# A change to a kernel

A Trainium2 kernel in Tile. Each change is traced through the code before it is run; then its result is given, and at the end why.

## The inputs

From the reference program:

~~~python
D_MODEL = 1024
BATCH = 1
SEQ = 512
DEPTH = 2
CHUNK = 64
GDN_HEADS = 8
GDN_DK = 128
GDN_DV = 128
GDN_CONV = 4
GDN_QK = GDN_HEADS * GDN_DK
GDN_V = GDN_HEADS * GDN_DV
GDN_IN = 2 * GDN_QK + 2 * GDN_V + 2 * GDN_HEADS
GDN_DT_MIN = 1e-3
GDN_DT_MAX = 1e-1
S5_GROUP = 16
S5_GROUPS = D_MODEL // S5_GROUP
S5_STATE = 64
S5_DT_MIN = 1e-3
S5_DT_MAX = 1e-1
D_FF = 11 * D_MODEL // 4
N_EXPERTS = 8
TOP_K = 2
D_FF_EXPERT = D_FF // 2
N_EVEN = (DEPTH + 1) // 2
N_ODD = DEPTH // 2
ALPHA = (2 * DEPTH) ** 0.25
BETA_INIT = (8 * DEPTH) ** -0.25
LN_EPS = 1e-5
NORM_EPS = 1e-6
HEAD_DIM = 64
A_HEADS = 6
A_NOPE = 64
A_ROPE = 32
A_V = 64
Q_LORA = 768
KV_LORA = 256
ROPE_THETA = 10000.0
B_HEADS = 6
DILATED_PATTERNS = ((128, 1), (512, 4), (2048, 16))
C_HEADS = 4
IDX_HEADS = 8
IDX_DIM = 64
TOPK_MAX = 256
Q_BLOCK = 128
A_WIDTH = A_HEADS * A_V
B_WIDTH = B_HEADS * HEAD_DIM
C_WIDTH = C_HEADS * HEAD_DIM
MIX_WIDTH = A_WIDTH + B_WIDTH + C_WIDTH
N_ALIBI = B_HEADS + C_HEADS
def setup_inputs(seed=0):
    out = dict(first_inputs(seed))
    for name, value in second_inputs(seed + 1).items():
        if name != "x":
            out[name + "_2"] = value
    return out
def setup_inputs(seed=0):
    import zlib
    import numpy as np
    out = dict(_drawn_inputs(seed))
    spreads = {}
    factors = {'gdn_norm_g': 6.693,
     's5_lam_re': 8.0,
     's5_lam_im': 3.652,
     's5_log_dt': 3.563,
     's5_b_re': 4.418,
     's5_b_im': 4.339,
     's5_c_re': 4.316,
     's5_c_im': 4.614,
     'moe_b_router': 8.0,
     'b_ada_2': 6.07,
     'q_norm_g_2': 8.0,
     'kv_norm_g_2': 8.0,
     'w_uk_2': 2.756}
    for name, (base, spread) in spreads.items():
        noise = np.random.default_rng([zlib.crc32(name.encode()), seed]).standard_normal(out[name].shape)
        drawn = base * np.exp(spread * noise) if base else spread * noise
        out[name] = jnp.asarray(drawn.astype(out[name].dtype))
    for name, factor in factors.items():
        out[name] = (out[name] * factor).astype(out[name].dtype)
    return out
~~~

## The kernel

This version passes the check below. Parts that the changes do not touch are left out, as marked.

~~~python
import math
from contextlib import ExitStack, nullcontext
import numpy as np
import concourse.bass as bass
import concourse.tile as tile
from concourse import mybir
from concourse._compat import with_exitstack
FT = mybir.dt.float32
FR = mybir.dt.float32r
I32 = mybir.dt.int32
U8 = mybir.dt.uint8
AF = mybir.ActivationFunctionType
OP = mybir.AluOpType
# ... lines 14 to 16 left out
D = 1024
T = 512
# ... lines 19 to 22 left out
ALPHA = 4.0 ** 0.25
LN_EPS = 1e-5
# ... lines 25 to 27 left out
        self.tiles, self.kp = tiles, kp
    def __getitem__(self, i):
        return self.tiles[i[1] // self.kp][(i[0], i[1] % self.kp) + tuple(i[2:])]
class Core:
    def __init__(self, ctx, tc, A, out, dbg):
        self.tc, self.nc, self.A, self.out = tc, tc.nc, A, out
# ... lines 34 to 36 left out
        self.raw = pool("raw", 3)
        self.wpool = pool("wpool", 4)
        self.xp = pool("xp", 1)
        self.small = pool("small", 4)
        self.ps = pool("ps", 1, space=PSUM)
# ... lines 42 to 44 left out
    def bank(self, tag, name):
        ids = self.groups[tag]
        ids.append(ids.pop(0))
        return self.bank_at(ids[-1], name)
    def bank_at(self, i, name):
        return self.ps.tile([128, 512], FT, tag=f"b{i}", name=name, bufs=1)
    def hi(self, dst, src, **kw):
        return self.nc.scalar.activation(dst, src, AF.Copy, **kw)
    def lo(self, dst, src, hi, eng=None):
        return (eng or self.nc.vector).tensor_tensor(dst, src, hi.bitcast(FT), op=OP.subtract)
    def weights(self, src, k, n, dst=None, pin=False, eng=None):
        r = self.raw.tile([128, 2048], FT, tag="raw", name="raw")[:, :k * n]
        self.nc.sync.dma_start(r, src)
        return self.split(r, k, n, dst, pin, eng)
    def split(self, r, k, n, dst=None, pin=False, eng=None):
        kp = -(-k // 2)
        hs, ls = [], []
# ... lines 62 to 66 left out
                h = self.wpool.tile([128, 1024], FR, tag="wh", name="wh")[:, :m]
# ... lines 68 to 78 left out
        mm(ps, wh, xh, start=start, stop=False)
        mm(ps, wh, xl, start=False, stop=False)
        return mm(ps, wl, xh, start=False, stop=stop)
    def mm3s(self, ps, ah, al, wh, wl, start, stop):
        mm = self.nc.tensor.matmul
        mm(ps, ah, wh, start=start, stop=False)
        mm(ps, ah, wl, start=False, stop=False)
        return mm(ps, al, wh, start=False, stop=stop)
    def rsqrt(self, *args, **kw):
        for _ in self.rsqrt_steps(*args, **kw):
            pass
    def rsqrt_steps(self, y, x, n, iters=3, pin=False):
# ... lines 91 to 94 left out
        xh = self.small.tile([128, 32], FT, tag="rs_x", name="rs_x")[:, :n]
# ... lines 96 to 105 left out
        nc, A = self.nc, self.A
# ... lines 107 to 109 left out
        self.ident, self.tri_incl, self.tri_strict, self.ones = (self.cst[:, i, :] for i in range(4))
        self.x32 = None
    def new_x(self, want32=True):
        if want32:
            self.x32 = self.xp.tile([128, 8, T], FT, tag="x32", name="x32")
        self.xh = self.xp.tile([128, 8, T], FR, tag="xh", name="xh")
        self.xl = self.xp.tile([128, 8, T], FR, tag="xl", name="xl")
# ... lines 117 to 123 left out
    def ln_add(self, m, c=slice(0, T)):
# ... lines 125 to 129 left out
        else:
            sq = (self.sq() if callable(self.sq) else self.sq[m % 2])[:, c]
            nc.scalar.activation(sq, r, AF.Square)
            eng = nc.gpsimd if m < 6 and c == slice(0, T) else nc.vector
# ... lines 134 to 158 left out
    def ln_apply(self, hf, g, b, parts, each, mod, tmp, steps, now):
# ... lines 160 to 166 left out
        def scale(m):
# ... lines 168 to 173 left out
        def shift(m):
            if mod:
                order(v.tensor_tensor(x[:, m], x[:, m], pn, op=OP.add))
            else:
                eng = v if parts or m % 2 else nc.gpsimd
# ... lines 179 to 192 left out
        def low(m):
            eng = v if mod or m % 2 == 0 else nc.gpsimd
# ... lines 195 to 210 left out
    def norm(self, g, b, tmp, banks, apart=False, parts=True, each=None, eps=LN_EPS, mod=None):
# ... lines 212 to 227 left out
    def last_tiles(self, jobs, residual, norm):
        last = None
        for hf in range(2):
            c = slice(256 * hf, 256 * hf + 256)
            for m, p, n, w in jobs:
                late = hf and m == 7
                with self.tc.issue_after(last.ins) if last else nullcontext(), self.tc.issue_after(self.ln_row.ins) if late and len(jobs) > 2 else nullcontext():
                    for k in range(n):
                        wh, wl, xh, xl = w(k)
# ... lines 237 to 244 left out
        for hf in range(2):
# ... lines 246 to 249 left out
    def gdn(self, dram):
        with ExitStack() as ctx:
            g1 = ctx.enter_context(self.tc.tile_pool(name="g1", bufs=1))
            g2 = ctx.enter_context(self.tc.tile_pool(name="g2", bufs=2))
            self._gdn(g1, g2, dram)
    def _gdn(self, g1, g2, dram):
        nc, tc, A = self.nc, self.tc, self.A
        mm = nc.tensor.matmul
        sm = self.small
        ident = self.ident
# ... lines 260 to 291 left out
        nc.scalar.activation(ez, az, AF.Exp, scale=-1.0)
# ... lines 293 to 322 left out
        zall = self.xp.tile([128, 4, 4, 2, 128], FT, tag="x32", name="zall")
# ... lines 324 to 333 left out
        def project(h):
# ... lines 335 to 337 left out
            for j in range(3):
                p = self.bank("pp", "pp")
                wh, wl = (w1, w1, w2)[j]
                ms = slice(128, 256) if j == 1 else slice(0, 128)
# ... lines 342 to 428 left out
        def invert():
# ... lines 430 to 443 left out
            D = [g1.tile([128, 8, 128], FT, tag=f"D{i}", name=f"D{i}") for i in (0, 1)]
# ... lines 445 to 449 left out
        def back(h, o, D):
# ... lines 451 to 486 left out
            ms = sm.tile([128, 4], FT, tag="ms", name="ms")
# ... lines 488 to 544 left out
        for pair in range(4):
            o, D = ready[pair]
# ... lines 547 to 560 left out
        self.x32 = self.xp.tile([128, 8, T], FT, tag="x32", name="x32")
# ... lines 562 to 569 left out
        jobs = []
# ... lines 571 to 585 left out
    def ffn(self):
        nc, tc, A = self.nc, self.tc, self.A
        with ExitStack() as ctx:
            f1 = ctx.enter_context(tc.tile_pool(name="f1", bufs=1))
# ... lines 590 to 592 left out
            for hf in range(2):
                hh = f1.tile([128, 11, T], FR, tag="hh", name="hh")
                hl = f1.tile([128, 11, T], FR, tag="hl", name="hl")
                ahead = {}
                if hf == 0:
                    jobs = []
# ... lines 599 to 604 left out
                for f in range(11):
                    if f in ahead:
                        ps = ahead[f]
                    else:
                        w = self.weights(A["w_13"][hf * 11 + f], 8, 256)
                        ps = []
                        for j in range(2):
                            p = self.bank("pc", "pf")
                            ms = slice(j * 128, (j + 1) * 128)
# ... lines 614 to 629 left out
                jobs = []
# ... lines 631 to 647 left out
    def cmul(self, eng, pool, o, a, b, shape, tag, conj=False):
        t = [pool.tile(list(shape), FT, tag=f"{tag}{i}", name=f"{tag}{i}") for i in range(2)]
        p, q = (OP.add, OP.subtract) if conj else (OP.subtract, OP.add)
        eng.tensor_tensor(t[0], a[1], b[1], op=OP.mult)
        eng.tensor_tensor(t[1], a[0], b[1], op=OP.mult)
        eng.tensor_tensor(o[0], a[0], b[0], op=OP.mult)
        eng.tensor_tensor(o[1], a[1], b[0], op=OP.mult)
        eng.tensor_tensor(o[0], o[0], t[0], op=p)
        eng.tensor_tensor(o[1], o[1], t[1], op=q)
    def rint(self, o, x, scale):
        v = self.nc.vector
        v.tensor_scalar(o, x, scale, 12582912.0, op0=OP.mult, op1=OP.add)
        v.tensor_scalar(o, o, 12582912.0, None, op0=OP.subtract)
# ... lines 661 to 680 left out
        v.tensor_tensor(y, y, e.bitcast(FT), op=OP.mult)
    def s5_prep(self, b1, b2):
        nc, tc, A = self.nc, self.tc, self.A
# ... lines 684 to 759 left out
        for hb in range(8):
# ... lines 761 to 767 left out
            nc.scalar.activation(ca[:, 1], ca[:, 1], AF.Copy, scale=-1.0)
# ... lines 769 to 774 left out
            for i in range(2):
                p = self.bank("pt", "pgt")
                for j in range(4):
                    nc.tensor.transpose(p[:, j * 128:(j + 1) * 128], gg[:, i, j].rearrange("p s c -> p (s c)"),
                                        self.ident)
# ... lines 780 to 787 left out
            p = self.bank("pt", "pk")
# ... lines 789 to 802 left out
    def s5(self):
        nc, tc, A = self.nc, self.tc, self.A
        v, g = nc.vector, nc.gpsimd
        mm = nc.tensor.matmul
        with ExitStack() as ctx:
            b1 = ctx.enter_context(tc.tile_pool(name="b1", bufs=1))
            b2 = ctx.enter_context(tc.tile_pool(name="b2", bufs=2))
# ... lines 810 to 812 left out
            ident = self.ident
            groups, self.groups = self.groups, dict(pu=[4, 5], fr=[0, 1, 2, 6], bk=[3, 7], pt=[7])
# ... lines 815 to 829 left out
            def project(B):
                w = self.weights(A["w_s5"][B], 8, 256)
                jobs = [(self.bank_at(2 * B + mp if B < 2 else 4 + mp, "pu"),
                         lambda k, ms=slice(mp * 128, (mp + 1) * 128): (w[0][:, k, ms], w[1][:, k, ms])) for mp in range(2)]
                if B < 2:
                    self.first_products(jobs)
                for mp, (p, prod) in enumerate(jobs):
                    if B > 1:
                        for k in range(8):
                            self.mm3(p, *prod(k), self.xh[:, k], self.xl[:, k], k == 0, k == 7)
                    nc.scalar.activation(u32[:, B, :, mp], p.rearrange("p (j s) -> p s j", s=8), AF.Copy)
            def front(B):
                Gt, Tab = load_in(B)
                un = b2.tile([128, 8, 8, 16], FT, tag="un", name="un", bufs=1)
                for hf in range(2):
                    p = self.bank("fr", "pun")
                    for s in range(4):
                        nc.tensor.transpose(p[:, s * 128:(s + 1) * 128],
                                            u32[:, B, 4 * hf + s].rearrange("p m j -> p (m j)"), ident)
# ... lines 849 to 851 left out
                for hf in range(2):
                    p = self.bank("fr", "pU")
                    for q in range(4):
                        nc.tensor.transpose(p[:, q * 128:(q + 1) * 128], un[:, 4 * hf + q].rearrange("p s c -> p (s c)"), ident)
# ... lines 856 to 876 left out
            def back(B, U, Hs):
# ... lines 878 to 894 left out
                ps = []
                for hf in range(2):
                    p = self.bank("bk", "pYt")
                    for t in range(4):
                        nc.tensor.transpose(p[:, t * 128:(t + 1) * 128], Yn[:, 4 * hf + t].rearrange("p q c -> p (q c)"), ident)
                    ps.append(p.rearrange("p (t m j) -> p t m j", m=2, j=64))
                ys = []
                for m in range(2):
                    mt = 2 * B + m
                    y = b2.tile([128, 64, 8], FT, tag="y", name="y")
                    for hf in range(2):
                        ts_ = slice(4 * hf, 4 * hf + 4)
                        v.scalar_tensor_tensor(y[:, :, ts_].rearrange("p j t -> p t j"), u32[:, B, ts_, m],
                                               dsk[:, mt:mt + 1], ps[hf][:, :, m], op0=OP.mult, op1=OP.add)
# ... lines 909 to 925 left out
            for mt in range(8):
                hid = u32[:, mt // 2].rearrange("p s m j -> p (s m j)")[:, mt % 2 * T:(mt % 2 + 1) * T]
                self.hi(self.xh[:, mt, :], hid)
                self.lo(self.xl[:, mt, :], hid, self.xh[:, mt, :])
    def moe(self):
        with ExitStack() as ctx:
            m1 = ctx.enter_context(self.tc.tile_pool(name="m1", bufs=1))
            m2 = ctx.enter_context(self.tc.tile_pool(name="m2", bufs=2))
            self._glu(m1, m2)
            self._moe(m1, m2)
    def _glu(self, m1, m2):
        nc, tc, A = self.nc, self.tc, self.A
        v = nc.vector
        mm = nc.tensor.matmul
        pin = tc.keep_in_program_order
        gr = m2.tile([128, D], FT, tag="y", name="gr")[:6]
# ... lines 942 to 944 left out
        gh = m2.tile([128, D], FR, tag="y", name="gh")[:6]
        self.hi(gh, gr)
        self.lo(gr, gr, gh)
        v.tensor_scalar(gr, gr, mk[:, 1:2], None, op0=OP.mult)
        self.gb = m1.tile([128, D], FR, tag="gb", name="gb")[:6]
        v.scalar_tensor_tensor(self.gb, gh.bitcast(FT), mk[:, 0:1], gr, op0=OP.mult, op1=OP.add)
        lg, lb = self.lnp(2)
        wr = self.wr
        dgw = m1.tile([128, 8, 137], FT, tag="hTl1", name="dgw")
        for m in range(8):
            nc.gpsimd.tensor_scalar(dgw[:, m, 0:128], self.ident, lg[:, m:m + 1], None, op0=OP.mult)
# ... lines 956 to 961 left out
        p = self.bank("pt", "prb")
# ... lines 963 to 966 left out
        rn = self.rn = m1.tile([128, 4, 8, 137], FT, tag="xg1", name="rn")
        acc = m1.tile([128, T], FT, tag="xg0", name="acc2")
        self.s2 = self.bank("pt", "s2")
        s2a = self.s2a = self.mc.tile([128, 4], FT, name="s2a")
        tmp = lambda n: m2.tile([128, T], FT, tag="xg", name=n)
        for m in range(8):
            w = self.weights(A["w_glu"][m], 8, 256)
            ps = []
            for j in range(2):
                p = self.bank("pp", "pglu")
                ms = slice(j * 128, (j + 1) * 128)
                with tc.issue_after(last.ins) if m > 1 else nullcontext():
                    for k in range(8):
                        now = self.mm3(p, w[0][:, k, ms], w[1][:, k, ms], self.xh[:, k], self.xl[:, k], k == 0, k == 7)
                ps.append(p)
            last = now
            s = tmp("sg")
            nc.scalar.activation(s, ps[1], AF.Sigmoid)
            v.tensor_tensor(s, s, ps[0], op=OP.mult)
            r = self.x32[:, m, :]
            v.scalar_tensor_tensor(r, r, ALPHA, s, op0=OP.mult, op1=OP.add)
# ... lines 988 to 998 left out
            for hf in range(2):
                p = self.bank("pc", "prn")[:, :274].rearrange("p (i n) -> p i n", n=137)
# ... lines 1001 to 1004 left out
            if 0 < m < 7:
                for j in range(2):
                    self.ada_sum(m1, 2 * m - 2 + j)
    def _moe(self, m1, m2):
        nc, tc, A = self.nc, self.tc, self.A
        v, g = nc.vector, nc.gpsimd
        mm = nc.tensor.matmul
        pin = tc.keep_in_program_order
        ident = self.ident
        rc, mc, rn = self.rc, self.mc, self.rn
        t48 = lambda name: mc.tile([128, 4, 8], FT, name=name)
        t4 = lambda name: mc.tile([128, 4], FT, name=name)
# ... lines 1017 to 1026 left out
        ring = [self.raw.tile([128, 2048], FT, tag="raw", name="ring") for _ in range(3)]
# ... lines 1028 to 1044 left out
        def new_pre(u):
            return self.xp.tile([128, 2, 2048], FR, tag=("xl", "x32")[u], name="pre")
        pre = [new_pre(u) for u in range(2)]
        main.take(dst=(pre[0][:, 0], pre[0][:, 1]), pin=True, eng=g)
        main.take(dst=(pre[1][:, 0], pre[1][:, 1]), pin=True, eng=g)
        L = mc.tile([128, 4, 9], FT, name="L")
        pin(v.tensor_reduce(L, rn[:, :, :, 128:137].rearrange("p i m c -> p i c m"), op=OP.add, axis=AX.X))
        mu, va, rs = t4("mu"), t4("va_"), t4("rs")
        ms = mc.tile([128, 4, 2], FT, name="ms_")
        pin(v.tensor_scalar(mu, L[:, :, 8], 1.0 / D, None, op0=OP.mult))
        pin(v.tensor_tensor(va, self.s2[:, 4:8], self.s2a, op=OP.add))
        pin(v.tensor_scalar(ms[:, :, 0], mu, -1.0, None, op0=OP.mult))
        pin(v.tensor_tensor(rs, mu, mu, op=OP.mult))
        pin(v.scalar_tensor_tensor(va, va, 1.0 / D, rs, op0=OP.mult, op1=OP.subtract))
        pin(v.tensor_scalar(va, va, 0.0, LN_EPS, op0=OP.max, op1=OP.add))
        self.rsqrt(rs, va, 4, pin=True)
        pin(v.tensor_tensor(ms[:, :, 1], va, rs, op=OP.mult))
        cols = mc.tile([128, 4, 3, 2], FR, name="ncol")
        pin(v.tensor_copy(cols[:, :, 0], ms))
        pin(v.tensor_tensor(cols[:, :, 1], ms, cols[:, :, 0].bitcast(FT), op=OP.subtract))
        pin(v.tensor_copy(cols[:, :, 2], ms))
        prow = self.bank("pt", "prow")
        for i in range(4):
            nc.tensor.transpose(prow[:6, i * 128:(i + 1) * 128], cols[:, i].rearrange("p a b -> p (a b)").bitcast(FT),
                                ident)
# ... lines 1070 to 1077 left out
        pin(v.tensor_tensor(t1, G1, bc(mu), op=OP.mult))
        pin(v.tensor_tensor(t1, L[:, :, 0:8], t1, op=OP.subtract))
        pin(v.tensor_tensor(t1, t1, bc(rs), op=OP.mult))
# ... lines 1081 to 1091 left out
        pp = self.bank("pt", "ppos")
        f2 = lambda t: t.rearrange("p i e -> p (i e)")
        mm(pp[:, 0:32], self.tri_strict, f2(sel), start=True, stop=False)
        mm(pp[:, 0:32], self.ones, f2(cs[:, 0:4]), start=False, stop=True)
        mm(pp[:, 32:40], self.ones, cs[:, 4], start=True, stop=True)
        pos = mc.tile([128, 40], FT, name="pos")
        pin(v.tensor_copy(pos, pp[:, :40]))
        cnt = pos[:, 32:40]
        pos = pos[:, :32].rearrange("p (i e) -> p i e", e=8)
        q0 = t4("q0")
# ... lines 1102 to 1107 left out
        xn = self.xp.tile([128, 4, D], FT, tag="xh", name="xn")
        nh = [m1.tile([128, D], FR, tag=f"hT{t}", name="nh") for t in ("h0", "l0", "h1", "l1")]
        nl = m1.tile([128, 2, D], FR, tag="raw4", name="nl")
        nl = [nl[:, 0], nl[:, 1]] + [m2.tile([128, D], FR, tag="y", name="nl") for _ in range(2)]
        XG = [m1.tile([128, 2, 8, 2, 128], FR, tag="xg0", name="xg")]
        O = [self.bank("pp", "pO") for _ in range(3)] + [self.bank("pt", "pO")]
        for o in O:
            mm(o, self.z1[0:1].to_broadcast([1, 128]), self.z1[0:1].to_broadcast([1, 512]), start=True, stop=False)
        for hf in range(2):
            c = slice(512 * hf, 512 * hf + 512)
            ps = []
            for i in range(4):
                p = self.bank("pc", "pxn")
                mm(p, ident, rn[:, i, 4 * hf:4 * hf + 4, 0:128], start=True, stop=False)
                mm(p, rows[:, i * 128:(i + 1) * 128], self.gb[:, c], start=False, stop=True)
                ps.append(p)
            for i in range(4):
                col = rs[:, i:i + 1]
                nc.scalar.activation(nh[i][:, c], ps[i], AF.Copy, scale=col)
                pin(v.scalar_tensor_tensor(nl[i][:, c], ps[i], col, nh[i][:, c].bitcast(FT), op0=OP.mult, op1=OP.subtract))
# ... lines 1128 to 1134 left out
            for j in range(2 * hf, 2 * hf + 2):
                th, tl = (XG[0][:, a, 2 * j:2 * j + 2].rearrange("p k b n -> p (k b n)") for a in range(2))
                self.hi(th, O[j])
                pin(self.lo(tl, O[j], th))
        for i in range(4):
            nc.scalar.dma_start(self.xn_d[i * 128:(i + 1) * 128, :], xn[:, i])
        ring.append(m1.tile([128, 2048], FT, tag="raw4", name="ring"))
        main.load(3)
        XG.append(m1.tile([128, 2, 8, 2, 128], FR, tag="xg1", name="xg"))
# ... lines 1144 to 1146 left out
        den, q7, g7 = t4("den"), t4("q7"), t4("g7")
# ... lines 1148 to 1150 left out
        hotT = m1.tile([128, 2, T], FR, tag="gb", name="hotT")
        def lists():
# ... lines 1153 to 1163 left out
            pin(v.tensor_scalar(qf, qf, 12582912.0, None, op0=OP.subtract))
# ... lines 1165 to 1177 left out
        def gates():
            v.tensor_tensor(gate, lg[:, :, 0:8], m8[:, :, 0:1].to_broadcast([128, 4, 8]), op=OP.subtract)
# ... lines 1180 to 1182 left out
            v.tensor_scalar(den, den, ALPHA, None, op0=OP.mult)
# ... lines 1184 to 1192 left out
            v.tensor_tensor(own, own, rest, op=OP.subtract)
# ... lines 1194 to 1200 left out
            p = self.bank("pc", "pq7")
# ... lines 1202 to 1207 left out
        def fetch(blocks, e):
            xs = []
            for b in blocks:
                q = place(e, b)
                x = m2.tile([128, D], FT, tag="xg", name="xgn")
# ... lines 1213 to 1216 left out
        def turn(xs, xt, b0=0):
            for b, x in enumerate(xs, b0):
                for hf in range(2):
                    p = self.bank("pc", "pxg")
                    for k in range(4):
                        kk = 4 * hf + k
                        nc.tensor.transpose(p[:, k * 128:(k + 1) * 128], x[:, kk * 128:(kk + 1) * 128], ident)
# ... lines 1224 to 1226 left out
                    self.lo(xt[:, 1, ks, b], q, xt[:, 0, ks, b])
        def expert(e, blocks, xt, weights, start=None, nxt=None, first=(), then=None, extra=None):
# ... lines 1229 to 1231 left out
            hT = {b: [m1.tile([128, 11, 128], FR, tag=f"hT{t}{b % 2}", name="hT") for t in "hl"] for b in blocks}
            hb = {}
            def flush(cc, tag="pp"):
                nk = 2 if cc < 5 else 1
                p = self.bank(tag, "phT")
                for bi, b in enumerate(blocks):
                    for j in range(nk):
                        c = (bi * nk + j) * 128
                        nc.tensor.transpose(p[:, c:c + 128], hb[cc, b][:, j * 128:(j + 1) * 128], ident)
                for bi, b in enumerate(blocks):
                    q = p[:, bi * nk * 128:(bi + 1) * nk * 128]
                    th, tl = (t[:, 2 * cc:2 * cc + nk].rearrange("p k n -> p (k n)") for t in hT[b])
                    self.hi(th, q)
                    self.lo(tl, q, th)
            for cc in range(6):
# ... lines 1247 to 1250 left out
                ps = {b: self.bank("pc", "ph") for b in blocks}
                def product(w, u, b):
                    for k in range(4):
                        kk = 4 * u + k
                        self.mm3s(ps[b][:, :n], xt[:, 0, kk, b % 2], xt[:, 1, kk, b % 2], w[0][:, k],
# ... lines 1256 to 1262 left out
                else:
                    for u in range(2):
                        w = weights.take(pin=bool(mine) and cc == 1)
# ... lines 1266 to 1268 left out
                for b in blocks:
                    s = m2.tile([128, 256], FT, tag="sl", name="sl")
                    nc.scalar.activation(s[:, :h2], ps[b][:, :h2], AF.Silu)
                    hb[cc, b] = m2.tile([128, 256], FT, tag="hb", name="hb", bufs=4)
                    v.tensor_tensor(hb[cc, b][:, :h2], s[:, :h2], ps[b][:, h2:n], op=OP.mult)
# ... lines 1274 to 1276 left out
            for bi, b in enumerate(blocks):
                py[b] = [self.bank("pp", "py") if 2 * bi + j < 3 else self.bank("pt", "py") for j in range(2)]
            for u in range(6):
                w = weights.take()
                for k in range(2 if u < 5 else 1):
                    kk = 2 * u + k
                    for b in blocks:
                        for j in range(2):
                            c = slice(512 * j, 512 * j + 512)
                            last = self.mm3s(py[b][j], hT[b][0][:, kk], hT[b][1][:, kk], w[0][:, k, c], w[1][:, k, c],
                                      start=(kk == 0), stop=(kk == 10))
                if u == 0:
                    flush(5, "pc")
# ... lines 1290 to 1294 left out
            for b in blocks:
                if e == NE - 1 and not over:
                    yh, yl = own_y(b)
                    for j in range(2):
                        c = slice(512 * j, 512 * j + 512)
                        self.hi(yh[:, c], py[b][j])
                        self.lo(yl[:, c], py[b][j], yh[:, c])
                    continue
                y = m2.tile([128, D], FT, tag="y", name="y")
# ... lines 1304 to 1310 left out
        def own_y(b):
            return [XG[1][:, a].rearrange("p k b n -> p (k b n)")[:, b * D:(b + 1) * D] for a in range(2)]
        def spill(e, weights):
            turn(fetch((2, 3), e), XG[1])
            expert(e, (2, 3), XG[1], weights)
# ... lines 1316 to 1318 left out
            v.tensor_scalar(rel, rw, base, None, op0=OP.subtract)
# ... lines 1320 to 1326 left out
            for i in range(4):
                for j in range(2):
                    d = m2.tile([128, D], FT, tag="y", name="yspill")
# ... lines 1330 to 1333 left out
        for e in range(NE):
            if e == NE - 1:
                lo = m1.tile([128, 4, D], FT, tag="xg0", name="ylo")
                hi = [m2.tile([128, D], FT, tag=t, name="yhi") for t in ("y", "y", "xg", "xg")]
                for i in range(4):
                    for j, d in ((1, lo[:, i]), (0, hi[i])):
# ... lines 1340 to 1342 left out
                def nxt(_):
                    for i in range(4):
                        for j, d in ((1, lo[:, i]), (0, hi[i])):
# ... lines 1346 to 1350 left out
                n_most = nc.values_load(mosti[0:1, 0:1], min_val=0, max_val=T)
                with tc.If(n_most > 256):
                    others = Stream([(eo, n) for eo in range(NE) for n in range(18)] + [(e, n) for n in range(2, 6)], main.taken)
                    for i in range(4):
                        others.load(i)
                    for eo in range(NE):
                        spill(eo, others)
            def then(e=e):
                if e + 1 < NE:
                    for u in range(2):
                        main.take(dst=(pre[u][:, 0], pre[u][:, 1]))
            n_e = nc.values_load(cnti[0:1, e:e + 1], min_val=0, max_val=T)
            at = main.taken
            extra = (lists, gates, None)[min(e, 2)]
            with tc.If(n_e > 128) as two:
                expert(e, (0, 1), XG[e % 2], main, start, nxt, first, then, extra)
            main.taken = at
            with two.Else():
                expert(e, (0,), XG[e % 2], main, start, nxt, first, then, extra)
        y2 = self.xp.tile([128, 4, D], FT, tag="x32", name="y2")
# ... lines 1371 to 1381 stand in the diff
                        mm(p, hotT[:, b, i * 128:(i + 1) * 128], ys[b][a][:, c], start=(a + b == 0), stop=(a + b == 2))
# ... lines 1383 to 1418 stand in the diff
        self.moe_scratch(dram)
        self.wr = pool.tile([128, 8, 8], FT, name="wr")
        nc.sync.dma_start(self.wr, A["w_router"])
        self.rc = pool.tile([128, 2, 8], FT, name="rc")
        nc.sync.dma_start(self.rc, A["router_c"].rearrange("(o a) e -> o a e", o=1).to_broadcast([128, 2, 8]))
        self.tid = pool.tile([128, 4], I32, name="tid")
        nc.sync.dma_start(self.tid, A["token_id"])
        self.slot = pool.tile([128, 2], FT, name="slot")
        nc.sync.dma_start(self.slot, A["slot_id"])
        self.iota = pool.tile([128, 256], FT, name="iota")
        nc.sync.dma_start(self.iota, A["iota"].to_broadcast([128, 256]))
        zero = pool.tile([128, 32], I32, name="zero")
        g.memset(zero, 0)
        g.dma_start(self.list_d.rearrange("(p c) o -> p (c o)", p=128), zero)
        self.z1 = pool.tile([128, 1], FR, name="z1")
        nc.scalar.activation(self.z1, zero[:, 0:1].bitcast(FT), AF.Copy)
# ... lines 1435 to 1439 left out
    def moe_scratch(self, dram):
        self.xn_d = dram.tile([T, D], FT, name="xn_d")
        self.x_d = [dram.tile([128, 8, T], FT, name=f"x_d{i}") for i in range(2)]
        self.y_d = dram.tile([NE * 256, D], FT, name="y_d")
        self.yo_d = dram.tile([256, D], FT, name="yo_d")
        self.list_d = dram.tile([NE * T, 1], I32, name="list_d")
    def lnp(self, i):
        t = self.small.tile([128, 2, 8], FT, tag="lnp", name="lnp")
        self.nc.gpsimd.dma_start(t, self.A["lnp"][i])
        return t[:, 0, :], t[:, 1, :]
    def ada(self, pool):
        nc, A = self.nc, self.A
# ... lines 1452 to 1460 left out
                    r = self.raw.tile([128, 2048], FT, tag="raw", name="adaraw").rearrange("p (k n) -> p k n", n=T)
# ... lines 1462 to 1472 left out
    def ada_sum(self, pool, j):
# ... lines 1474 to 1480 left out
        p = self.bank("pt", "pada")
# ... lines 1482 to 1485 left out
        if c >= 2:
            v.tensor_scalar(m, m, 1.0, 1.0 / ALPHA if c >= 4 else 1.0, op0=OP.add, op1=OP.mult)
    def second(self, dram):
        with ExitStack() as ctx:
            s1 = ctx.enter_context(self.tc.tile_pool(name="s1", bufs=1))
            self.cm = s1.tile([128, T], FT, name="cm")
            self.nc.gpsimd.dma_start(self.cm, self.A["bias"][10])
# ... lines 1493 to 1498 left out
    def rms_row(self, acc, n):
# ... lines 1500 to 1505 left out
        self.rsqrt(t[:, 4:8], t[:, :4], 4)
# ... lines 1507 to 1510 left out
    def attend(self, s1, h, q, k, rows, vals, bias, scale, pv):
# ... lines 1512 to 1514 left out
        for i in range(4):
# ... lines 1516 to 1520 left out
            v.tensor_tensor_reduce(s, p, bias(i, s), scale=-scale, scalar=3.0e38, op0=OP.add, op1=OP.min,
                                   accum_out=st[:, 0:1])
            nc.scalar.activation(s, s, AF.Exp, scale=-1.0, bias=st[:, 0:1], accum_out=st[:, 1:2])
# ... lines 1524 to 1526 left out
            for j in range(i + 1):
                nc.tensor.transpose(tp[:, 128 * j:128 * j + 128], s[:, 128 * j:128 * j + 128], self.ident)
# ... lines 1529 to 1535 left out
    def _second(self, l, s1):
        nc, tc, A = self.nc, self.tc, self.A
# ... lines 1538 to 1544 left out
        xh, xl = self.xh, self.xl
        def unit(u):
            return self.weights(A["w2_in"][l, u], 8, 256)
        def project(w, j):
            p = self.bank("pp", "pp")
            ms = slice(128 * j, 128 * j + 128)
            for k in range(8):
                self.mm3(p, w[0][:, k, ms], w[1][:, k, ms], xh[:, k], xl[:, k], k == 0, k == 7)
            return p
        def natural(w, n, i, kn=4, ah=None, al=None):
            ah, al = (xh, xl) if ah is None else (ah, al)
            p = self.bank("pp", "pn")[:, :n]
            a = slice(128 * i, 128 * i + 128)
            for u in range(len(w)):
                for k in range(kn):
                    self.mm3s(p, ah[:, kn * u + k, a], al[:, kn * u + k, a], w[u][0][:, k], w[u][1][:, k],
                              start=(u + k == 0), stop=(u == len(w) - 1 and k == kn - 1))
            return p
# ... lines 1563 to 1570 stand in the diff
            nc.scalar.activation(iq[:, t], p, AF.Copy, scale=0.125)
        p = project(self.weights(A["w2_ik"][l], 8, 128), 0)
        ik = s1.tile([128, T], FT, tag="q", name="ik", bufs=2)
        nc.scalar.activation(ik[0:64], p[0:64], AF.Copy)
        g.dma_start(ik[64:128], ik[0:64])
        kr = s1.tile([128, T], FT, tag="s", name="kr", bufs=4)
        v.tensor_tensor(kr[64:128], p[64:128], tab[64:128, 0], op=OP.mult)
        vc = s1.tile([128, 4, 256], FT, tag="vc", name="vc")
        wi = s1.tile([128, 4, 8], FT, tag="wi", name="wi")
        w = [self.weights(A["w2_nc"][l, u], 4, 264) for u in range(2)]
        for i in range(4):
            p = natural(w, 264, i)
            nc.scalar.activation(vc[:, i], p[:, :256], AF.Copy)
            v.tensor_scalar(wi[:, i], p[:, 256:264], 8.0 ** -0.5, None, op0=OP.mult)
        K6 = s1.tile([128, 6, T], FT, tag="K6", name="K6")
        p = self.bank("tp", "pkr")
        mm(p, self.rep[64:128], kr[64:128], start=True, stop=True, tile_position=(64, 0))
        for par in range(2):
            rs = slice(64, 128) if par == 0 else slice(0, 64)
            for t in range(3):
                nc.scalar.activation(K6[rs, 2 * t + par], p[rs], AF.Copy)
        wk = s1.tile([128, 1152], FT, tag="wk", name="wk")
        acc = {1: wk[:, 0:256], 2: wk[:, 256:640], 3: wk[:, 640:1152]}
        for i in (1, 2, 3):
            n = 128 * (i + 1)
            for hh in range(8):
                rs = slice(64 * (hh % 2), 64 * (hh % 2) + 64)
                p = self.bank("sc", "pix")[:, :n]
                mm(p, iq[rs, hh // 2, 128 * i:128 * i + 128], ik[rs, :n], start=True, stop=True,
                   tile_position=(rs.start, 0))
# ... lines 1601 to 1614 left out
        for u in range(3):
            w = unit(2 + u)
            for j in range(2):
                t = 2 * u + j
                nc.scalar.activation(X1[:, t], project(w, j), AF.Copy, scale=0.125 if t < 3 else 1.0)
        w = [self.weights(A["w2_nb"][l, u], 4, 384) for u in range(2)]
# ... lines 1621 to 1625 left out
        for j in range(2):
            p = project(w, j)
            t = s1.tile([128, T], FT, tag="s", name="cr", bufs=4)
            nc.scalar.activation(t, p, AF.Copy, scale=self.qg[:, l, 6 + j:7 + j])
# ... lines 1630 to 1635 left out
        for j in range(2):
            v.tensor_tensor(cr[j], cr[j], R, op=OP.mult)
            self.hi(ck[:, j], cr[j])
            last = self.lo(ck[:, 2 + j], cr[j], ck[:, j])
# ... lines 1640 to 1644 left out
        for u in range(2):
            w = unit(5 + u)
            for j in range(2):
                nc.scalar.activation(cqk[:, 2 * u + j], project(w, j), AF.Copy, scale=1.0 if u else 0.125)
        w = self.weights(A["w2_uk"][l], 2, 384)
        for t in range(3):
            p = self.bank("pp", "puk")
            for k in range(2):
                ms = slice(128 * t, 128 * t + 128)
                self.mm3(p, w[0][:, k, ms], w[1][:, k, ms], ck[:, k], ck[:, 2 + k], k == 0, k == 1)
            nc.scalar.activation(K6[0:64, 2 * t], p[0:64], AF.Copy)
            v.tensor_copy(K6[64:128, 2 * t + 1], p[64:128])
        va = s1.tile([128, 4, 384], FT, tag="va", name="va")
        w = self.weights(A["w2_uv"][l], 2, 384)
        for i in range(4):
            nc.scalar.activation(va[:, i], natural([w], 384, i, 2, ck[:, 0:2], ck[:, 2:4]), AF.Copy)
        gt = self.xp.tile([128, 8, T], FT, tag="x32", name="gt")
# ... lines 1662 to 1669 left out
        def table(i):
            t = s1.tile([128, T], FT, tag="bt", name="bt", bufs=2)
            g.dma_start(t, A["bias"][i])
            return t
        for h in range(6):
# ... lines 1675 to 1677 left out
            rs = slice(64 * (h % 2), 64 * (h % 2) + 64)
            self.attend(s1, h, bq[:, h // 2], bk[:, h // 2], rs, bv[:, :, 64 * h:64 * h + 64],
# ... lines 1680 to 1682 left out
        for h in range(4):
# ... lines 1684 to 1686 left out
            rs = slice(64 * (h % 2), 64 * (h % 2) + 64)
            def bias(i, s):
# ... lines 1689 to 1692 left out
            self.attend(s1, h, cqk[:, h // 2], cqk[:, 2 + h // 2], rs, vc[:, :, 64 * h:64 * h + 64],
                        bias, 1.0, pv)
# ... lines 1695 to 1698 left out
        for u in range(3):
            w = unit(12 + u)
            for j in range(2):
# ... lines 1702 to 1704 left out
                self.hi(cq[:, 0, t], p, scale=gc)
                v.scalar_tensor_tensor(cq[:, 1, t], p, gc, cq[:, 0, t].bitcast(FT), op0=OP.mult, op1=OP.subtract)
# ... lines 1707 to 1716 left out
        for h in range(6):
            if h % 2 == 0:
                pv = self.bank("pv", "pv")
                w = self.weights(A["w2_uq"][l, h // 2], 6, 256)
            p = self.bank("pp", "puq")
            ms = slice(128 * (h % 2), 128 * (h % 2) + 128)
            for k in range(6):
                self.mm3(p, w[0][:, k, ms], w[1][:, k, ms], cq[:, 0, k], cq[:, 1, k], k == 0, k == 5)
            q = s1.tile([128, T], FT, tag="q", name="q", bufs=2)
            v.tensor_tensor(q, p, tab[:, h % 2], op=OP.mult)
            self.attend(s1, h, q, K6[:, h], ones, va[:, :, 64 * h:64 * h + 64],
# ... lines 1728 to 1731 left out
        xh, xl = self.xh, self.xl
        for f in (3, 4, 5, 6, 7, 0, 1, 2):
            self.hi(xh[:, f], gt[:, f])
            self.lo(xl[:, f], gt[:, f], xh[:, f])
        self.x32 = self.xp.tile([128, 8, T], FT, tag="x32", name="x32")
        for k in range(8):
            g.dma_start(self.x32[:, k], self.x_d[l][:, k])
        self.ln_begin(s1, tag="PT", bufs=2)
        lg = self.lnp(4 + l)
        if l == 0:
            mo = self.modulation(1, *lg)
            kw = dict(mod=mo, each=lambda m, hf: hf and self.keep(1, m))
        else:
            kw = dict(parts=False, each=self.store)
        def residual(m, p, c=slice(0, T)):
            r = self.x32[:, m, c]
            v.scalar_tensor_tensor(r, p, mod[:, 16 + m:17 + m], r, op0=OP.mult, op1=OP.add)
        jobs = []
        for c in range(4):
            w = self.weights(A["w2_out"][l, c], 8, 256)
            for j in range(2):
                m = 2 * c + j
                if m > 3:
                    ms_ = slice(128 * j, 128 * j + 128)
                    jobs.append((m, self.bank_at((4, 5, 0, 1)[len(jobs)], "pp"), 8, lambda k, w=w, ms_=ms_, xh=xh, xl=xl: (w[0][:, k, ms_], w[1][:, k, ms_], xh[:, k], xl[:, k])))
# ... lines 1757 to 1760 left out
        self.last_tiles(jobs, residual, self.norm(*lg, tmp, (2, 3, 7, 6, 2, 6), apart=True, eps=LN_EPS / ALPHA ** 2, **kw))
    def store(self, m, hf):
        c = slice(256 * hf, 256 * hf + 256)
        self.nc.sync.dma_start(self.out[128 * m:128 * m + 128, c], self.x32[:, m, c])
    def keep(self, l, m):
        self.nc.scalar.dma_start(self.x_d[l][:, m], self.x32[:, m])
    def modulation(self, l, g, b):
        t = self.small.tile([128, 2, 8], FT, tag="modu", name="modu", bufs=1)
        m = self.mod[:, l]
        v = self.nc.vector
        v.tensor_tensor(t[:, 0], g, m[:, 8:16], op=OP.mult)
        v.tensor_tensor(t[:, 1], b, m[:, 8:16], op=OP.mult)
        v.tensor_tensor(t[:, 1], t[:, 1], m[:, 0:8], op=OP.add)
        return t[:, 0], t[:, 1]
@with_exitstack
def fused_kernel(ctx, tc, A, out, dbg=None, stages=None):
# ... lines 1777 to 1780 left out
    K.dump("xa", K.x32)
    K.s5_scratch(dram)
    with tc.tile_pool(name="pr1", bufs=1) as b1, tc.tile_pool(name="pr2", bufs=1) as b2:
# ... lines 1784 to 1786 left out
    K.dump("xb", K.x32)
    with tc.tile_pool(name="mc", bufs=1) as mc:
# ... lines 1789 to 1791 left out
    K.dump("xd", K.x32)
    K.groups = dict(pp=[4, 5], sc=[0, 1, 2], tp=[3, 7], pv=[6])
    K.second(dram)
def _layout(v):
    v = {k: np.asarray(a) for k, a in v.items()}
    c = np.ascontiguousarray
    A = {}
# ... lines 1799 to 1804 left out
    qk = np.concatenate([q.reshape(D, 8, 1, 128), k.reshape(D, 8, 1, 128)], axis=2).reshape(D, 2048)
# ... lines 1806 to 1815 left out
    A["lnp"] = c(np.stack([lg, lb], axis=1).transpose(0, 3, 1, 2))
    w13 = np.concatenate([v["ffn_w1"][0].reshape(D, 22, 1, 128), v["ffn_w3"][0].reshape(D, 22, 1, 128)], axis=2)
    A["w_13"] = ktile(w13.reshape(D, 2 * FF), 256)
# ... lines 1819 to 1828 left out
    glu = v["s5_w_glu"][0].reshape(D, 2, 8, 128).transpose(0, 2, 1, 3).reshape(D, 2 * D)
# ... lines 1830 to 1837 left out
    w2 = v["moe_w2"][0].reshape(NE, 11, 128, D)
# ... lines 1839 to 1843 left out
    g2, b2 = v["ln_g"][1, 0], v["ln_b"][1, 0]
# ... lines 1845 to 1853 left out
    stacks = {n: [] for n in ("w2_in", "w2_ik", "w2_nc", "w2_nb", "w2_uq", "w2_uk", "w2_uv", "w2_out")}
    for l in range(2):
        sizes = (768, 256, 32, 384, 384, 384, 256, 256, 256, 512, 64, 8, 1024)
        cq, ckv, kr, qb, kb, vb, qc, kc, vc, qi, ki, wi, gate = np.split(v["w_in_2"][l], np.cumsum(sizes)[:-1], axis=1)
        stacks["w2_in"].append(ktile(np.concatenate([qi, qb, kb, qc, kc, ckv, gate, cq], axis=1), 256))
# ... lines 1859 to 1872 left out
        A[n] = c(np.stack(w))
# ... lines 1874 to 1885 left out
    A["bias"] = c(np.stack(rows).astype(f))
# ... lines 1887 to 1896 left out
    ms = []
    for l in range(4, 7):
        b = 1 << l
        s, t = p[:, None], p[None, :]
        ms.append(((s // (2 * b) == t // (2 * b)) & ((s // b) % 2 == 1) & ((t // b) % 2 == 0)).astype(f))
    A["lmask"] = c(np.stack(ms, axis=1))
    A["eye16"] = np.eye(16, dtype=f)
    return A
def kernel(**inputs):
# ... lines 1906 to 1909 left out
    A = {n: nc.dram_tensor(n, a.shape, mybir.dt.from_np(a.dtype), kind="ExternalInput").ap() for n, a in arrays.items()}
    out = nc.dram_tensor("out", (D, T), FT, kind="ExternalOutput").ap()
# ... lines 1912 to 1915 left out
~~~

## The check

Each version is built for the chip and then run in the instruction-level simulator with its race detector on. The run must end, and the outputs must be finite and agree with the reference within bounds. A version can fail by a data race, a semaphore race, a deadlock, NaN or inf, wrong values, a read of memory that it has not written, or a refusal by the build. The simulator fills memory that was never written with NaN and refuses most reads of bytes that still belong to an earlier tile. Tile gives a tile its slot at its first write; tiles of one tag take their slots in the order in which the code first writes them, while other ready work may be reordered; a deadlock over slots is found when the kernel is built. The race detector takes semaphore waits and drains, with what follows from them, as order. Queue order serves between TensorE's matmuls and transposes, except in the row-tile case below; on another engine it does not order a compute instruction's write after an earlier compute instruction's read, whatever the distance. It also counts as data races, when nothing orders them, two engines on one PSUM bank and 32-partition quadrant, reads included; two matmuls from different row tiles of one tiling mode into one bank and quadrant; and two Pool instructions in which different Q7 cores both read or both write the same 16 partitions, the cores being counted from each operand's start partition. A wait on an engine's compute instruction covers its earlier compute instructions. Most reads of SBUF or PSUM bytes last written under another tensor's name are refused, padding included.

## Change 1, to the kernel above

~~~diff
--- before.py
+++ after.py
@@ -1371,11 +1371,13 @@
         sm1 = mc.tile([128, 4, 2], FT, name="sm1")
         sm2 = mc.tile([128, 4, 2], FT, name="sm2")
         ys = [own_y(b) for b in range(2)]
-        banks = ["pc"] * 4 + ["pp"] * 3 + ["pt"]
         junk = m1.tile([128, 2, 512], FT, tag="hTh0", name="junk")
+        mu, va = t4("mu2"), t4("va2")
+        lg_, lb_ = self.lnp(3)
+        ls, lt = self.modulation(0, lg_, lb_)
         for i in range(4):
             for j in range(2):
-                p = self.bank(banks[2 * i + j], "pyo")
+                p = self.bank_at(2 * i + j, "pyo")
                 c = slice(512 * j, 512 * j + 512)
                 for b in range(2):
                     for a in range(2):
@@ -1383,36 +1385,42 @@
                 v.scalar_tensor_tensor(y2[:, i, c], p, g7[:, i:i + 1], xn[:, i, c], op0=OP.mult, op1=OP.add,
                                        accum_out=sm1[:, i, j:j + 1])
                 nc.scalar.activation(junk[:, j], y2[:, i, c], AF.Square, accum_out=sm2[:, i, j:j + 1])
-        mu, va = t4("mu2"), t4("va2")
-        pin(v.tensor_tensor(mu, sm1[:, :, 0], sm1[:, :, 1], op=OP.add))
-        pin(v.tensor_tensor(va, sm2[:, :, 0], sm2[:, :, 1], op=OP.add))
-        pin(v.tensor_scalar(mu, mu, 1.0 / D, None, op0=OP.mult))
-        pin(v.tensor_tensor(rs, mu, mu, op=OP.mult))
-        pin(v.scalar_tensor_tensor(va, va, 1.0 / D, rs, op0=OP.mult, op1=OP.subtract))
-        pin(v.tensor_scalar(va, va, 0.0, LN_EPS / ALPHA ** 2, op0=OP.max, op1=OP.add))
-        self.rsqrt(rs, va, 4, pin=True)
-        pin(v.scalar_tensor_tensor(mu, mu, -1.0, rs, op0=OP.mult, op1=OP.mult))
-        ps = [self.bank(b, "pxo") for b in banks]
-        for i in range(4):
-            a = rs[:, i:i + 1], mu[:, i:i + 1]
-            if i % 2:
-                nc.scalar.activation(y2[:, i], y2[:, i], AF.Identity, scale=a[0], bias=a[1])
-            else:
-                pin(v.tensor_scalar(y2[:, i], y2[:, i], a[0], a[1], op0=OP.mult, op1=OP.add))
-        for i in range(4):
-            for m in range(8):
-                nc.tensor.transpose(ps[m][:, i * 128:(i + 1) * 128], y2[:, i, m * 128:(m + 1) * 128], ident)
-        lg_, lb_ = self.lnp(3)
-        ls, lt = self.modulation(0, lg_, lb_)
+        for hf in range(2):
+            q = slice(2 * hf, 2 * hf + 2)
+            v.tensor_tensor(mu[:, q], sm1[:, q, 0], sm1[:, q, 1], op=OP.add)
+            v.tensor_tensor(va[:, q], sm2[:, q, 0], sm2[:, q, 1], op=OP.add)
+            v.tensor_scalar(mu[:, q], mu[:, q], 1.0 / D, None, op0=OP.mult)
+            v.tensor_tensor(rs[:, q], mu[:, q], mu[:, q], op=OP.mult)
+            v.scalar_tensor_tensor(va[:, q], va[:, q], 1.0 / D, rs[:, q], op0=OP.mult, op1=OP.subtract)
+            v.tensor_scalar(va[:, q], va[:, q], 0.0, LN_EPS / ALPHA ** 2, op0=OP.max, op1=OP.add)
+            self.rsqrt(rs[:, q], va[:, q], 2)
+            v.scalar_tensor_tensor(mu[:, q], mu[:, q], -1.0, rs[:, q], op0=OP.mult, op1=OP.mult)
+            for i in (2 * hf, 2 * hf + 1):
+                a = rs[:, i:i + 1], mu[:, i:i + 1]
+                if i % 2:
+                    nc.scalar.activation(y2[:, i], y2[:, i], AF.Identity, scale=a[0], bias=a[1])
+                else:
+                    v.tensor_scalar(y2[:, i], y2[:, i], a[0], a[1], op0=OP.mult, op1=OP.add)
         self.new_x()
-        for m in range(8):
-            c = slice(m, m + 1)
-            h = m1.tile([128, T], FT, tag=f"hT{'hl'[m % 2]}{m // 2 % 2}", name="h")
-            nc.scalar.activation(self.xh[:, m], ps[m], AF.Identity, bias=lt[:, c], scale=ls[:, c])
-            pin(v.tensor_scalar(h, ps[m], ls[:, c], lt[:, c], op0=OP.mult, op1=OP.add))
-            pin(self.lo(self.xl[:, m], h, self.xh[:, m]))
-            nc.scalar.activation(self.x32[:, m], ps[m], AF.Identity, bias=lb_[:, c], scale=lg_[:, c])
-            self.keep(0, m)
+        for hf in range(2):
+            cs_ = slice(256 * hf, 256 * hf + 256)
+            for mp in range(4):
+                p = self.bank_at(mp, "pxo")
+                for j in range(2):
+                    for i in range(2):
+                        nc.tensor.transpose(p[:, 256 * j + 128 * i:256 * j + 128 * i + 128],
+                                            y2[:, 2 * hf + i, (2 * mp + j) * 128:(2 * mp + j + 1) * 128], ident)
+                for j in range(2):
+                    m = 2 * mp + j
+                    c = slice(m, m + 1)
+                    pj = p[:, 256 * j:256 * j + 256]
+                    h = m1.tile([128, T], FT, tag=f"hT{'hl'[m % 2]}{m // 2 % 2}", name="h")[:, :256]
+                    nc.scalar.activation(self.xh[:, m, cs_], pj, AF.Identity, bias=lt[:, c], scale=ls[:, c])
+                    v.tensor_scalar(h, pj, ls[:, c], lt[:, c], op0=OP.mult, op1=OP.add)
+                    self.lo(self.xl[:, m, cs_], h, self.xh[:, m, cs_])
+                    nc.scalar.activation(self.x32[:, m, cs_], pj, AF.Identity, bias=lb_[:, c], scale=lg_[:, c])
+                    if hf:
+                        self.keep(0, m)
     def moe_begin(self, pool, dram):
         nc, A, g = self.nc, self.A, self.nc.gpsimd
         self.mc = pool
@@ -1563,8 +1571,8 @@
         iq = s1.tile([128, 4, T], FT, tag="ic", name="iq")
         jobs = []
         for u in range(2):
-            w = self.weights(A["w2_in"][l, u], 8, 256, eng=g if u else None)
-            jobs += [(self.bank_at((4, 5, 0, 1)[2 * u + j], "pp"), lambda k, w=w, ms=slice(j * 128, (j + 1) * 128): (w[0][:, k, ms], w[1][:, k, ms]))
+            w = self.weights(A["w2_in"][l, u], 8, 256, eng=None if l and u == 0 else g)
+            jobs += [(self.bank_at((4, 5, 0, 1)[2 * u + j] if l else 4 + 2 * u + j, "pp"), lambda k, w=w, ms=slice(j * 128, (j + 1) * 128): (w[0][:, k, ms], w[1][:, k, ms]))
                      for j in range(2)]
         self.first_products(jobs)
         for t, (p, _) in enumerate(jobs):
~~~

### Trace

1. Diff, hunk by hunk.
 - (a) The `banks` list goes. `mu2`, `va2`, `self.lnp(3)` and `self.modulation(0, lg_, lb_)` move above the output loop (pool `mc`; `small` tags `lnp` and `modu`).
 - (b) The output products use `self.bank_at(2 * i + j, "pyo")`, that is tags b0 to b7.
 - (c) The statistics split into two halves of two columns. `rsqrt` gets n=2, the `pin` calls vanish, and `y2` is still normalised in place.
 - (d) The eight `pxo` banks, each holding 512 columns of one m, become four per half, `bank_at(mp)` with mp 0 to 3. Each holds two m of 256 columns.
 - (e) Transposes, `xh`, `xl` and `x32` writes go half by half inside one loop after `new_x()`. `h` is sliced to 256 columns. `keep(0, m)` runs when hf is 1.
 - (f) In `_second`, for l=0 both weight units split with `eng=g`, and the four `iq` banks are 4, 5, 6, 7 instead of 4, 5, 0, 1.

2. Hunk (a). Are the moved tiles written before they are read? `lnp` writes its whole [128, 2, 8] tile by DMA. `modulation` writes `t[:, 0]` and `t[:, 1]` from it and from `self.mod[:, 0]`. The last `ada_sum` calls are in `_glu`, at m = 6 (2m-2+j gives 10 and 11), which stands before `_moe`. The move therefore reads nothing early. Tag `modu` has `bufs=1`; the printed use after this one is `modulation(1, ...)`, in `_second`. `ls`, `lt` are last read in the `xh` and `h` lines, earlier in program order, so that slot can be released.

3. Hunk (b). i=0 takes banks 0 and 1, i=1 takes 2 and 3, i=3 takes 6 and 7. Each is one [128, 512] fp32 tile, exactly 2 KiB, used once. Earlier holders are the experts' tiles, whose readers all precede. Each bank has four matmuls per output (b and a loops), flagged start at a+b = 0 and stop at a+b = 2. Two pairs, (0,1) and (1,0), lie between, so does the printed stop at a+b=2 mark only the last? Pairs run (0,0), (0,1), (1,0), (1,1), with sums 0, 1, 1, 2, so it does.

4. Hunk (c). For hf=0, `q` is columns 0:2, and `sm1[:, q, 0]` was written by the j=0 accumulations of i=0 and 1. For hf=1 the columns are 2:4. `rsqrt(rs[:, q], va[:, q], 2)` matches the printed signature `(y, x, n, iters=3, pin=False)`, and its scratch is `[128, 32]` cut to `[:, :n]`. The body of `rsqrt_steps` is left out. Are the halves complete? i=0,1 scale `y2[:, 0]`, `y2[:, 1]`; i=2,3 the rest. Every column of `rs` and `mu` used is written first under its own name. Dropping `pin` leaves the data dependencies, which Tile orders by semaphore. Values agree with the old formula.

5. Hunk (d), indices. For hf=0, mp=0, j=1, i=1, the transpose writes p[:, 384:512] from `y2[:, 1, 128:256]`, which is m=1 and tokens 128 to 255. `pj` is p[:, 256:512], written to `xh[:, 1, 0:256]`. For hf=1, mp=3, j=1, i=0 the source is `y2[:, 2, 896:1024]` and the target is `xh[:, 7, 256:512]`. The token mapping is right. All transposes into one bank are fp32 with disjoint columns, and these `nc.tensor.transpose` calls do not accumulate across them.

6. Hunk (e), slots. Which tiles share tags in `xp`? The pool is `pool("xp", 1)`. `y2 = self.xp.tile([128, 4, D], FT, tag="x32", name="y2")`, and `new_x` makes `self.x32 = self.xp.tile([128, 8, T], FT, tag="x32", name="x32")`. Both are 16384 bytes per partition in the same single slot. `xh` replaces `xn` (tag `xh`), whose last reads are the output loop's `xn[:, i, c]`; that closes. `xl` replaces `pre[0]`, last read by experts; that closes too.

7. So when may `x32` take its slot? Its first write is `nc.scalar.activation(self.x32[:, m, cs_], pj, ...)` at hf=0, mp=0, j=0. The slot must be free of `y2`, and a tile's release depends on all of its accessors. The accessors of `y2` are the in-place scalings and the 32 transposes, sixteen of them at hf=1. In the former code all 32 transposes stood before `self.x32` was first written and had eight banks, so `y2` could be released. Now they do not.

8. Could the sixteen hf=1 transposes run first, since other ready work may be reordered? They write `self.bank_at(mp, "pxo")`, with tags b0 to b3 and `bufs=1`. At hf=0, mp=0..3 take b0, b1, b2, b3. At hf=1, mp=0 asks for b0 a second time, and its first write needs the hf=0 tile of b0 released. That tile's accessors include `nc.scalar.activation(self.x32[:, 0, 0:256], pj, ...)` and the same for m=1.

9. Trace by hand. Transposes hf=0 fill b0..b3. ScalarE writes `xh[:, 0, 0:256]`, VectorE writes `h` and `xl`. The `x32` write of m=0 waits for `y2`'s release. `y2`'s release waits for the transpose hf=1, mp=0. That transpose waits for b0. b0's release waits for the `x32` read of `pj`, which is the first instruction in the chain. The cycle is closed. Free banks 4 to 7 do not help, since the tag names b0 explicitly. Later mp of hf=1 wait on b1 to b3 in the same way.

10. Does any line give `x32` another home? `new_x(want32=True)` is called with no argument and creates the tile with tag `x32` and no `bufs` override, and `y2` is not copied elsewhere. The cycle depends on no data and on no schedule.

11. Remaining places. `h` at tags hTh0, hTl0, hTh1, hTl1 reuses `junk`'s slot at hTh0 after the Square reads and writes. Only 256 columns are written and the same 256 read. In hunk (f), banks 4 to 7 are four distinct tags, and `eng=g` splits touch SBUF raw and weight tiles, with no PSUM; the bodies of `split` and `first_products` are partly left out. The GpSimd elementwise subtract on SBUF used here is legal.

12. Weighing. Indices, operands and statistics hold. The fault is the slot cycle between tag `x32` (one buffer, `y2` against the new `x32`) and tag b0 (one buffer, first half against second half). It is certain on every schedule and comes up while Tile allocates slots, before simulation. The forecast is a deadlock found by the build.

Verdict before the run: it deadlocks (chance of passing: 3 in 100).

### Result

The version deadlocked.

~~~text
DeadlockException: Deadlock detected!
Tile modu_29212 (needed by I-29213, InstTensorTensor from kernel.py::1779) is waiting for a slot of tag 'modu' (without tag= or offset=, a tile's tag is its name) of pool 'small' (bufs=1); all of that tag's slots are held by modu_26070.
Tile wh_26546 (needed by I-26548, InstActivation from kernel.py::52) is waiting for a slot of tag 'wh' (without tag= or offset=, a tile's tag is its name) of pool 'wpool' (bufs=4); all of that tag's slots are held by wh_26326, wh_26330, wh_26338, wh_26342.
Tile raw_26899 (needed by I-26900, InstDMACopy from kernel.py::57) is waiting for a slot of tag 'raw' (without tag= or offset=, a tile's tag is its name) of pool 'raw' (bufs=3); all of that tag's slots are held by raw_26544, raw_26586, raw_26596.
Tile pxo_26241 (needed by I-26242, InstMatmult from kernel.py::1411) is waiting for a slot of tag 'b0' of pool 'ps' (bufs=1); all of that tag's slots are held by pxo_26181.
Tile pxo_26258 (needed by I-26259, InstMatmult from kernel.py::1411) is waiting for a slot of tag 'b1' of pool 'ps' (bufs=1); all of that tag's slots are held by pxo_26196.
Tile pxo_26275 (needed by I-26276, InstMatmult from kernel.py::1411) is waiting for a slot of tag 'b2' of pool 'ps' (bufs=1); all of that tag's slots are held by pxo_26211.
Tile pxo_26292 (needed by I-26293, InstMatmult from kernel.py::1411) is waiting for a slot of tag 'b3' of pool 'ps' (bufs=1); all of that tag's slots are held by pxo_26226.
Tile x32_26178 (needed by I-26190, InstActivation from kernel.py::1421) is waiting for a slot of tag 'x32' (without tag= or offset=, a tile's tag is its name) of pool 'xp' (bufs=1); all of that tag's slots are held by y2_26062.
If the tiles on a line above must be live at the same time, raise bufs= for their tag or give some of them another tag.
  line 1920, in kernel: with tile.TileContext(nc, schedule_with_timeline_sim=True) as tc:
~~~

## Trying a fix

Steps 6 to 9 found this fault. The message ties it: `x32_26178` waits for `y2_26062`, and `pxo_26241` (b0) waits for `pxo_26181`, likewise b1 to b3; the modu, wh and raw lines likely queue behind. `y2` needs a slot outside `x32`; 16 KiB tag `xg0`, past `ylo`, keeps the halved banks.

~~~diff
--- before.py
+++ after.py
@@ -1368,5 +1368,5 @@
             with two.Else():
                 expert(e, (0,), XG[e % 2], main, start, nxt, first, then, extra)
-        y2 = self.xp.tile([128, 4, D], FT, tag="x32", name="y2")
+        y2 = m1.tile([128, 4, D], FT, tag="xg0", name="y2")
         sm1 = mc.tile([128, 4, 2], FT, name="sm1")
         sm2 = mc.tile([128, 4, 2], FT, name="sm2")
~~~

With `y2` in `xg0`, the first half's `x32` writes wait only for the older holder `pre`, so banks b0 to b3 are released and the second half's transposes can run. `xg0` already holds `ylo` of the same shape, so no space is added, and no printed line after `y2` is made reads `ylo` or `XG[0]`. The products read `XG[1]`. What remains is a fault hidden by the deadlock, in the left-out bodies or the reordered `_second` banks; that risk looks small. Chance of passing: 87 in 100.

The patched version passed the check.

The pass confirms that moving `y2` to `xg0` removes the deadlock; the patched version was not run on a chip. The patch cures the fault for the check and keeps all of the change. In exchange, the first write of `y2` waits for the last use of `ylo`. Putting the second half's transposes in banks 4 to 7 would also break the cycle, but gives up keeping those banks free. The pass tests no hunk alone.

## Why change 1 failed

The message shows tiles waiting for a free slot of their tag. A slot comes free only after every access, read or write, of its present tile. A cycle forms when one of those accesses needs a slot that cannot come free until the waiting write has run.

In the passing kernel `ps = [self.bank(b, "pxo") for b in banks]` held eight banks, and all 32 transposes stood before the first write of the new `x32`. Each transpose had its bank without any `x32` write, so `y2` could be released.

On a chip. The build stops while the instructions are being ordered, so no program exists and nothing reaches a chip.

The trace in hindsight. The forecast was right. Steps 6 to 9 decided it, and the message confirms the slot waits.

Step 7 is false in one list: "The accessors of `y2` are the in-place scalings and the 32 transposes". The eight `scalar_tensor_tensor` writes and eight Square reads are accessors too; they come earlier, so the cycle stands.

Step 4 leaned on the mostly unseen body of `rsqrt_steps`, and step 11 on the partly unseen `split` and on the mostly unseen `first_products`. The patched version differs from the failing one only in `y2`'s home, so its pass settles both places for the check.

To carry over. When a change starts writing a tile before the last accesses of the tile whose slot it must take, follow those remaining accesses to the slots they need. If one of them needs a slot that cannot come free until the blocked write, or work that waits for it, has run, the build deadlocks.
